# A change to a kernel

A Trainium2 kernel in raw Bass. Each change is traced through the code before it is run; then its result is given, and at the end why.

## The inputs

From the reference program:

~~~python
D_MODEL = 2048
BATCH = 1
SEQ = 256
DEPTH = 2
N_MIXERS = 2
HEAD_DIM = 128
N_QK_HEADS = D_MODEL // HEAD_DIM
N_V_HEADS = 2 * N_QK_HEADS
QK_DIM = N_QK_HEADS * HEAD_DIM
V_DIM = N_V_HEADS * HEAD_DIM
GDN_CONV_DIM = 2 * QK_DIM + V_DIM
GDN_PROJ_DIM = GDN_CONV_DIM + V_DIM + 4 * N_V_HEADS
SHORT_CONV_WIDTH = 5
CHUNK = 64
CONF_WIDTH = 31
FFN_HIDDEN = (8 * D_MODEL + 3 * 256 - 1) // (3 * 256) * 256
N_GDN_LAYERS = (DEPTH + 1) // 2
N_CONF_LAYERS = DEPTH // 2
RMS_EPS = 1e-6
LN_EPS = 1e-5
L2_EPS = 1e-6
kernel_name = "hybrid_gdn_conformer_encoder"
_drawn_inputs = setup_inputs
def setup_inputs(seed: int = 0) -> dict:
    key = jax.random.key(seed)
    ks = iter(jax.random.split(key, 32))
    f32 = jnp.float32
    nrm = lambda shape, s: jax.random.normal(next(ks), shape, f32) * s
    D = D_MODEL
    dt = jnp.exp(jax.random.uniform(next(ks), (N_GDN_LAYERS, 2, N_V_HEADS), f32,
                                    float(np.log(1e-3)), float(np.log(1e-1))))
    return {
        "x": nrm((BATCH, SEQ, D), 1.0),
        "c": nrm((BATCH, D), 1.0),
        "ada_w": nrm((DEPTH, D, 6 * D), 0.5 * D ** -0.5),
        "ada_b": nrm((DEPTH, 6 * D), 0.02),
        "norm_w": 1.0 + nrm((DEPTH, 4, D), 0.1),
        "gdn_in_w": nrm((N_GDN_LAYERS, D, GDN_PROJ_DIM), D ** -0.5),
        "gdn_conv_w": nrm((N_GDN_LAYERS, SHORT_CONV_WIDTH, GDN_CONV_DIM), SHORT_CONV_WIDTH ** -0.5),
        "gdn_A_log": jnp.log(jax.random.uniform(next(ks), (N_GDN_LAYERS, 2, N_V_HEADS), f32, 1.0, 16.0)),
        "gdn_dt_bias": dt + jnp.log(-jnp.expm1(-dt)),
        "gdn_norm_w": 1.0 + nrm((N_GDN_LAYERS, HEAD_DIM), 0.1),
        "gdn_out_w": nrm((N_GDN_LAYERS, V_DIM, D), V_DIM ** -0.5),
        "cf_pw1_w": nrm((N_CONF_LAYERS, D, 2 * D), D ** -0.5),
        "cf_pw1_b": nrm((N_CONF_LAYERS, 2 * D), 0.02),
        "cf_dw_w": nrm((N_CONF_LAYERS, CONF_WIDTH, D), CONF_WIDTH ** -0.5),
        "cf_dw_b": nrm((N_CONF_LAYERS, D), 0.02),
        "cf_ln_w": 1.0 + nrm((N_CONF_LAYERS, D), 0.1),
        "cf_ln_b": nrm((N_CONF_LAYERS, D), 0.02),
        "cf_pw2_w": nrm((N_CONF_LAYERS, D, D), D ** -0.5),
        "cf_pw2_b": nrm((N_CONF_LAYERS, D), 0.02),
        "ffn_in_w": nrm((DEPTH, D, 2 * FFN_HIDDEN), D ** -0.5),
        "ffn_out_w": nrm((DEPTH, FFN_HIDDEN, D), FFN_HIDDEN ** -0.5),
    }
def setup_inputs(seed=0):
    import zlib
    import numpy as np
    out = dict(_drawn_inputs(seed))
    spreads = {}
    factors = {'cf_pw1_b': 5.313, 'cf_dw_b': 3.037, 'cf_ln_b': 5.366, 'cf_pw2_b': 3.136}
    for name, (base, spread) in spreads.items():
        noise = np.random.default_rng([zlib.crc32(name.encode()), seed]).standard_normal(out[name].shape)
        drawn = base * np.exp(spread * noise) if base else spread * noise
        out[name] = __import__('jax').numpy.asarray(drawn.astype(out[name].dtype))
    for name, factor in factors.items():
        out[name] = (out[name] * factor).astype(out[name].dtype)
    return out
~~~

## The kernel

This version passes the check below. Parts that the changes do not touch are left out, as marked.

~~~python
import concourse.bass as bass
from concourse import mybir
from contextlib import ExitStack, contextmanager
P = 128
D = 2048
T = 256
TT = T // P
KC = D // P
NSL = 512
KT = 4
TILE = KT * NSL
HQ, HV = 16, 32
QKV = 2 * HQ * P + HV * P
NQKV = QKV // NSL
VD = HV * P
# ... lines 16 to 19 left out
HID = 5632
GRP = HID // NSL
# ... lines 22 to 24 left out
class Tally:
    def __init__(self, sem, n=0):
        self.sem, self.n, self.off = sem, n, 0
    def inc(self, instruction):
        instruction.then_inc(self.sem, 1)
        self.n += 1
# ... lines 31 to 35 left out
    def loop(self, engine, start, end, per):
        n0 = self.n
        with engine.Fori(start, end) as i:
            self.off = (i - start) * per
            yield i
        assert self.n == n0 + per
        self.n, self.off = n0 + per * (end - start), 0
def build(nc, x_in, c_in, ada_w, ada_b, norm_w, gdn_in_w, gdn_conv_w, gdn_A_log, gdn_dt_bias,
          gdn_norm_w, gdn_out_w, cf_pw1_w, cf_pw1_b, cf_dw_w, cf_dw_b, cf_ln_w, cf_ln_b,
          cf_pw2_w, cf_pw2_b, ffn_in_w, ffn_out_w, out):
    F32, F32R = mybir.dt.float32, mybir.dt.float32r
    ALU = mybir.AluOpType
    ACT = mybir.ActivationFunctionType
# ... lines 49 to 63 stand in the diff
    S_P1 = S_F0 + 6 * GRP
    S_P2 = S_P1 + 8
    S_F1 = S_P2 + 4
    stack = ExitStack()
    with stack:
        def sb(name, shape, dt=F32, at=stack):
            return at.enter_context(nc.sbuf_tensor(name, shape, dt))
        def sem(name):
            return stack.enter_context(nc.semaphore(name))
# ... lines 73 to 83 left out
        wraw = sb("wraw", [P, 4, TILE])
        whi = sb("whi", [P, 2, TILE], F32R)
        wlo = sb("wlo", [P, 2, TILE], F32R)
        ident = sb("ident", [P, P])
        ones = sb("ones", [P, P])
        NV_NORM, NV_ADAB, NV_C, NV_CONV, NV_DW, NV_CF = 0, 128, 320, 336, 656, 1152
        vec = sb("vec", [P, 1232])
        V_PW1B, V_DWB, V_LNW, V_LNB = NV_CF, NV_CF + 32, NV_CF + 48, NV_CF + 64
        cond = sb("cond", [P, KC])
        mod = sb("mod", [P, 12, KC])
        aff = sb("aff", [P, 4, KC])
        cwc = sb("cwc", [P, 4, KC])
        st = sb("st", [P, 8, TT])
        spart = sb("spart", [P, TT, 4])
        epsr = sb("epsr", [P, 3])
        alog = sb("alog", [P, 2, 64])
# ... lines 100 to 102 left out
        aring = sb("aring", [P, 2, D], at=ada_st)
        aacc = sb("aacc", [P, 2, D], at=ada_st)
        p1 = ExitStack()
        hf = sb("hf", [P, 2, 4, T], at=p1)
        p1a = ExitStack()
        stage = sb("stage", [P, 12, P], at=p1a)
        y1 = sb("y1", [P, TT, D], at=p1a)
# ... lines 110 to 115 left out
        kst = sb("kst", [P, 4, T], at=p1)
        ev = sb("ev", [P, 2, TT, NSL], at=p1)
        zw = sb("zw", [P, TT, NSL], at=p1)
        gwb = sb("gwb", [P, 4, P], at=p1)
        kks = sb("kks", [P, 4, TT, 32], at=p1)
        ba = sb("ba", [P, TT, P], at=p1)
        p0 = ExitStack()
        aring0 = sb("aring0", [P, 4, D], at=p0)
        p0.close()
        h_hi = sb("h_hi", [P, KC, T], F32R, at=p1)
        h_lo = sb("h_lo", [P, KC, T], F32R, at=p1)
        p1.close()
        gates = ExitStack()
        bt = sb("bt", [P, 3, TT, P], at=gates)
# ... lines 130 to 132 left out
        tri = sb("tri", [P, 4, P], at=gates)
        gates.close()
        inner = ExitStack()
        skk = sb("skk", [P, 32, 32], at=inner)
        inner.close()
        ada_st.close()
# ... lines 139 to 144 stand in the diff
        p2a = ExitStack()
        t64 = sb("t64", [P, 2, 4, TT, P], at=p2a)
        rv = sb("rv", [P, 2, 2, 4, P], at=p2a)
# ... lines 148 to 156 left out
        dec = sb("dec", [P, 2, 4, 2, 3, P], at=p2a)
        osq = sb("osq", [P, 4, P], at=p2a)
        og = sb("og", [P, 4, P], at=p2a)
# ... lines 160 to 169 stand in the diff
        o_hi = sb("o_hi", [P, HV, T], F32R, at=p2)
        o_lo = sb("o_lo", [P, HV, T], F32R, at=p2)
        yg = sb("yg", [P, TT, D], at=p2)
        dump0 = sb("dump0", [P, NSL], at=p2)
        sb("apart2", [P, 512], at=p2)
        cwb0 = sb("cwb0", [P, D], at=p2)
# ... lines 176 to 202 left out
        psg = stack.enter_context(nc.psum_tensor("psg", [P, 2, TT, NSL], F32))
        pst = stack.enter_context(nc.psum_tensor("pst", [P, 4, T], F32))
        psn = stack.enter_context(nc.psum_tensor("psn", [P, 4, T], F32))
# ... lines 206 to 208 left out
        ps_o = psn[:, 0:2, :].rearrange("p a (b m) -> p (a b) m", m=P)
        ps_oT = psn[:, 2:4, :]
        w_land = [sem(f"w_land{i}") for i in range(4)]
        w_hi = sem("w_hi")
        w_lo = sem("w_lo")
        w_used = sem("w_used")
# ... lines 215 to 226 stand in the diff
        cond_ok = sem("cond_ok")
        sq_ok = sem("sq_ok")
        ms_ok = sem("ms_ok")
        rt_ok = sem("rt_ok")
        rs_ok = sem("rs_ok")
        xn_ok = sem("xn_ok")
        pre_tr = sem("pre_tr")
        hf_v, hf_s = sem("hf_v"), sem("hf_s")
        pre_hi = sem("pre_hi")
        pre_lo = sem("pre_lo")
        aff_ok = sem("aff_ok")
# ... lines 238 to 263 left out
        gw_land = sem("gw_land")
        c_land, skk_land = sem("c_land"), sem("skk_land")
        c_init = sem("c_init")
# ... lines 267 to 314 left out
        gdn_in, gdn_out = gdn_in_w[0], gdn_out_w[0]
        pw1, pw2 = cf_pw1_w[0], cf_pw2_w[0]
        @block.sync
        def _(sp):
            def load_w(g, slot, src, dst=None, unsplit=0, raw=False):
                if raw:
                    sp.wait_ge(w_used, g - 3)
                elif not isinstance(g, int) or g >= 4:
                    sp.wait_ge(w_lo, g - 3 - unsplit)
                sp.dma_start(tile4(wraw[:, slot, :]) if dst is None else dst, src).then_inc(w_land[slot], 16)
            def load_ada(a, ring, flat, k):
# ... lines 326 to 328 left out
                if not isinstance(a, int) or a >= 2:
                    sp.wait_ge(a_used, a - 1)
                sp.dma_start(ring[:, slot, :], ada_w[layer][ds(k * P, P), ds(part * D, D)]).then_inc(a_land[slot], 16)
            load_ada.slot = 0
            def load_ada0(a):
                if a >= 4:
# ... lines 335 to 347 stand in the diff
                sp.dma_start(stage[0:r, 4 + n, :], conv_rows[n * P:n * P + r, :]).then_inc(vec_land, 16)
            dw_rows = cf_dw_w[0].rearrange("k (b p) -> (k b) p", p=P)
            for n in range(4):
                r = min(P, dw_rows.shape[0] - n * P)
                sp.dma_start(stage[0:r, 7 + n, :], dw_rows[n * P:n * P + r, :]).then_inc(vec_land, 16)
            r0 = 0
            for src in (cf_pw1_b, cf_dw_b, cf_ln_w, cf_ln_b):
# ... lines 355 to 370 stand in the diff
                    if j == 2:
                        load_ada(32 + s, aring, (0, 2), s)
# ... lines 373 to 381 left out
            def load_rr(h):
                sp.dma_start(rr[:, :, :].rearrange('p c t -> p (c t)'), d_rr[ds(h, 1)].rearrange("a c t -> (a c t)").partition_broadcast(P)).then_inc(rr_land, 16)
# ... lines 384 to 511 left out
        def _(pe):
            mm = nc.tensor.matmul
            def tr(dst, src):
                return nc.tensor.transpose(dst, src, ident[:, :])
# ... lines 516 to 524 left out
            def tile(g, slot, ps, a_hi, a_lo, kcs, first, last, width=NSL, ready=None):
                pe.wait_ge(w_hi, g + 1 - unsplit[0])
                if ready:
                    pe.wait_ge(*ready)
                for j, kc in enumerate(kcs):
                    wh = whi[:, slot, j * width:(j + 1) * width]
                    for n, a in enumerate((a_hi, a_lo)):
                        for t in range(TT):
                            mm(ps[:, t, 0:width], a[:, kc, t * P:(t + 1) * P], wh,
                               start=first and j + n == 0, stop=False)
                pe.wait_ge(w_lo, g + 1 - unsplit[0])
                for j, kc in enumerate(kcs):
                    wl = wlo[:, slot, j * width:(j + 1) * width]
                    for t in range(TT):
                        i = mm(ps[:, t, 0:width], a_hi[:, kc, t * P:(t + 1) * P], wl, start=False,
                               stop=last and j == len(kcs) - 1)
                i.then_inc(w_used, 1)
            def pre(n, src):
                for q in range(4):
                    if q == 0:
                        pe.wait_ge(xn_ok, TT * (n + 1))
                    if q >= 2:
                        pe.wait_ge((hf_v, hf_s)[q % 2], 2 * n + 1)
                    ps = (pst, psn)[q % 2]
                    for j in range(4):
                        for t in range(TT):
                            i = tr(ps[:, j, t * P:(t + 1) * P], src[:, t, (4 * q + j) * P:(4 * q + j + 1) * P])
                    i.then_inc(pre_tr, 1)
            def fin(a_end, acc):
                pe.wait_ge(a_used, a_end)
# ... lines 555 to 585 stand in the diff
                    if not isinstance(s, int) or s >= 2:
                        pe.wait_ge(conv_done, s - 1)
                    for b in range(4):
                        for t in range(TT):
                            i = tr(pst[:, b, t * P:(t + 1) * P], ev[:, 1 - par, t, b * P:(b + 1) * P])
# ... lines 591 to 598 left out
                if j == 1 and lag2 == "v":
# ... lines 600 to 603 left out
                    vps = psn[:, :, :].rearrange("p (t a) b -> p t (a b)", t=TT)
# ... lines 605 to 608 left out
            def gate_sums():
# ... lines 610 to 618 left out
            def gate_rows():
                pe.wait_ge(c_v, C_ROWT)
                for t in range(TT):
                    i = tr(psn[:, 2, t * P:(t + 1) * P], rowsT[:, t, :])
                i.then_inc(c_p, 1)
            def kk(n):
                pe.wait_ge(kst_land, 16 * (n + 1))
                pe.wait_ge(vb_ev, n + 1)
                for b in range(4):
                    for t in range(TT):
# ... lines 629 to 637 stand in the diff
                    qkv_slice(2 + 2 * i + s, s, True, "n")
            for s in range(10, NQKV):
                if 11 <= s <= 14:
                    pe.wait_ge(kk_ev, 4 * (s - 10))
                qkv_slice(s, s % 2, True, "v")
                if s < 14:
                    kk(s - 10)
            def z_slice(z, par, lag1=False, lag2=None, first=False):
                S = S_Z + z
                pe.wait_ge(ps_read, S - 1)
# ... lines 648 to 866 left out
        def _(dve):
            tt, ts, stt = nc.vector.tensor_tensor, nc.vector.tensor_scalar, nc.vector.scalar_tensor_tensor
            unsplit = [0]
            def lo(g, j):
                dve.wait_ge(w_hi, g + 1 - unsplit[0])
                tt(wlo[:, j % 2, :], wraw[:, j % 4, :], whi[:, j % 2, :].bitcast(F32), SUB).then_inc(w_lo, 1)
            def ada(a, par, ring, acc, k, first=False):
                dve.wait_ge(a_land[par], 8 * (a - 2 * KC - par) + 16)
                c = cond[:, ds(k, 1)]
                if first:
                    ts(acc, ring[:, par, :], c, None, MUL).then_inc(a_used, 1)
                else:
                    dve.wait_ge(a_used, a)
                    stt(acc, ring[:, par, :], c, acc, MUL, ADD).then_inc(a_used, 1)
# ... lines 881 to 884 left out
            def pre(n, xn, hi, lo_, hfb, mods, low0, weights=None):
                dve.wait_ge(mod_ok, mods)
                stt(aff[:, n, :], mod[:, 3 * n + 1, :], 1.0, vec[:, NV_NORM + 2 * n * KC:NV_NORM + (2 * n + 1) * KC],
                    ADD, MUL).then_inc(aff_ok, 1)
                for t in range(TT):
                    dve.wait_ge(sq_ok, TT * n + t + 1)
                    r = st[:, 2 * n, t:t + 1]
                    ts(r, r, 1.0 / D, RMS_EPS, MUL, ADD).then_inc(ms_ok, 1)
                    dve.wait_ge(rt_ok, TT * n + t + 1)
                    nc.vector.reciprocal(r, r).then_inc(rs_ok, 1)
                    dve.wait_ge(rs_ok, TT * n + t + 1)
                    ts(xn[:, t, :], x[:, t, :], r, None, MUL).then_inc(xn_ok, 1)
                dve.wait_ge(aff_ok, n + 1)
                if hi is None:
                    for q in (0, 2):
                        dve.wait_ge(pre_tr, 4 * n + q + 1)
                        for j in range(4):
                            kc = 4 * q + j
                            i = ts(hfb[:, kc, :], pst[:, j, :], aff[:, n, kc:kc + 1], mod[:, 3 * n, kc:kc + 1], MUL, ADD)
                        i.then_inc(hf_v, 1)
                    return
                def low(q):
                    dve.wait_ge((hf_v, hf_s)[q % 2], 2 * n + q // 2 + 1)
                    dve.wait_ge(pre_hi, (0, 4, 8, 8)[n] + q + 1)
                    tt(lo_[:, 4 * q:4 * q + 4, :], hfb[:, q % 2], hi[:, 4 * q:4 * q + 4, :].bitcast(F32),
                       SUB).then_inc(pre_lo, 1)
                for q in (0, 2):
                    dve.wait_ge(pre_tr, 4 * n + q + 1)
                    if q:
                        dve.wait_ge(pre_lo, low0 + 1)
                    for j in range(4):
                        kc = 4 * q + j
                        i = ts(hfb[:, 0, j, :], pst[:, j, :], aff[:, n, kc:kc + 1], mod[:, 3 * n, kc:kc + 1], MUL, ADD)
                    i.then_inc(hf_v, 1)
                    if q == 0 and weights:
                        weights()
                    low(q // 2)
                low(2)
                low(3)
            def post_col(n, j, yb, cw):
                dve.wait_ge(yq_ok, 8 * n + 2 * j + 2)
                yj = yb[:, :, j * NSL:(j + 1) * NSL]
                tt(yj, yj, cw[:, j * NSL:(j + 1) * NSL].unsqueeze(1).broadcast_to([P, TT, NSL]), MUL).then_inc(yc_ok, 1)
            def post(n, yb, cw):
                r = st[:, 2 * n + 1, :]
                dve.wait_ge(yq_ok, 8 * (n + 1))
                nc.vector.tensor_reduce(r, spart[:, :, :], axis=AX, op=ADD).then_inc(yr_ok, 1)
                dve.wait_ge(yr_ok, 3 * n + 1)
                ts(r, r, 1.0 / D, RMS_EPS, MUL, ADD).then_inc(yr_ok, 1)
                post_col(n, 3, yb, cw)
                dve.wait_ge(yrt_ok, n + 1)
                nc.vector.reciprocal(r, r).then_inc(yr_ok, 1)
                dve.wait_ge(yr_ok, 3 * n + 3)
                dve.wait_ge(yc_ok, 4 * (n + 1))
                for t in range(TT):
                    stt(x[:, t, :], yb[:, t, :], st[:, 2 * n + 1, t:t + 1], x[:, t, :], MUL, ADD).then_inc(x_up, 1)
            def cw_col(n, mods):
# ... lines 942 to 973 stand in the diff
                return ap.rearrange("p (d h v) -> p d v h", d=2, v=2)
            def dv(ap):
# ... lines 976 to 986 stand in the diff
                pr.inc(stt(bt[:, 2].rearrange(flat), bt[:, 0].rearrange(flat), 0.0, bt[:, 1].rearrange(flat), MIN, SUB))
                pr.wait(dve)
                pr.inc(tt(bt[:, 2, :, 64:128], bt[:, 2, :, 64:128], alog[:, 0:1, :].broadcast_to([P, TT, 64]), MUL))
                assert pr.n == C_G
            def gate_c():
                incl = psn[:, 0, 0:P].rearrange("p (t c) -> p t c", t=TT)
# ... lines 993 to 1002 left out
            def gate_d():
# ... lines 1004 to 1006 left out
            def decay():
                dve.wait_ge(s_land, 16)
                dve.wait_ge(sq_ok, TT)
# ... lines 1010 to 1029 left out
            taps = Tally(tap)
            def conv(s, par, blocks):
# ... lines 1032 to 1035 left out
                for n, k in enumerate((2, 0, 1, 3, 4)):
                    off = k - 2
                    a, b = max(0, -off), T - max(0, off)
                    if n:
                        dve.wait_ge(tap, taps.at())
                    for blk in blocks:
                        w = vec[:, ds(NV_CONV + k * (QKV // P) + 4 * s + blk, 1)]
                        src, dst = pst[:, blk, a + off:b + off], cv[:, par, blk, a:b]
                        if n == 0:
                            i = ts(dst, src, w, None, MUL)
                        else:
                            i = stt(dst, src, w, dst, MUL, ADD)
                        if n == 4 and blk == 3:
                            i.then_inc(conv_done, 1)
                        else:
                            taps.inc(i)
# ... lines 1052 to 1064 stand in the diff
                    extra[1]()
                lo(g + 2, G_QKV + 2)
                if lag:
                    conv(s - 1, 1 - par, (1, 2))
                if extra[2]:
                    extra[2]()
                lo(g + 3, G_QKV + 3)
                if lag:
# ... lines 1073 to 1084 stand in the diff
                if n < 2:
                    decay_kk((2 * n, 2 * n + 1))
                elif n < 4:
                    conv(NQKV - 1, 1, (2 * n - 4, 2 * n - 3))
                if n == 4:
                    assert pr.n == C_DEC
# ... lines 1091 to 1363 left out
        def _(act):
            av = nc.scalar.activation
            def hi(g, j):
                act.wait_ge(w_land[j % 4], 4 * (g - j % 4) + 16)
                if not isinstance(g, int) or g >= 2:
                    act.wait_ge(w_used, g - 1)
                av(whi[:, j % 2, :], wraw[:, j % 4, :], ACT.Copy).then_inc(w_hi, 1)
            dump = psg[:, :, :, :].rearrange("p a b n -> p (a b n)")
            def squares(n, ready):
                for t in range(TT):
                    act.wait_ge(*ready(t))
                    if n or t:
# ... lines 1376 to 1382 stand in the diff
                for t in range(TT):
                    if 8 * n + 2 * j + t:
# ... lines 1385 to 1387 left out
                    av(dump_at, yb[:, t, j * NSL:(j + 1) * NSL], ACT.Square, accum_out=spart[:, t, j:j + 1]
                       ).then_inc(yq_ok, 1)
            def out_root(n):
                act.wait_ge(yr_ok, 3 * n + 2)
                av(st[:, 2 * n + 1, :], st[:, 2 * n + 1, :], ACT.Sqrt).then_inc(yrt_ok, 1)
            def pre(n, hi_, hfb, low0):
                act.wait_ge(aff_ok, n + 1)
                def odd(q):
                    act.wait_ge(pre_tr, 4 * n + q + 1)
                    if q == 3 and hi_ is not None:
                        act.wait_ge(pre_lo, low0 + 2)
                    for j in range(4):
                        kc = 4 * q + j
                        i = av(hfb[:, kc, :] if hi_ is None else hfb[:, 1, j, :], psn[:, j, :], ACT.Identity, bias=mod[:, 3 * n, kc:kc + 1],
                               scale=aff[:, n, kc:kc + 1])
                    i.then_inc(hf_s, 1)
                def high(q):
                    act.wait_ge((hf_v, hf_s)[q % 2], 2 * n + q // 2 + 1)
                    av(hi_[:, 4 * q:4 * q + 4, :], hfb[:, q % 2], ACT.Copy).then_inc(pre_hi, 1)
                odd(1)
                if hi_ is None:
                    odd(3)
                    return
                high(0)
                high(1)
# ... lines 1413 to 1425 stand in the diff
                av(sv[:, :, :], cv[:, par, :, :], ACT.Silu).then_inc(silu_done, 1)
                act.wait_ge(silu_done, s + 1)
                act.wait_ge(nrm_done, s)
                av(sq[:, :, :], sv[:, :, :], ACT.Square).then_inc(l2sq_done, 1)
            def v_silu(s, par):
# ... lines 1431 to 1433 left out
                av(sv[:, :, :], cv[:, par, :, :], ACT.Silu).then_inc(silu_done, 1)
            def qk_log(s):
                act.wait_ge(nrm_done, s + 1)
                act.wait_ge(kn_ready, s)
                av(rn[:, :, :], psn[:, :, :], ACT.Ln, bias=epsr[:, 0:1]).then_inc(ln_done, 1)
            def qk_norm(s):
                act.wait_ge(ln_done, s + 1)
                av(rn[:, :, :], rn[:, :, :], ACT.Exp, scale=-0.5).then_inc(rn_done, 1)
            def v_back(s):
                act.wait_ge(vb_done, s - 7)
                act.wait_ge(kn_out, 16 * s)
# ... lines 1445 to 1451 stand in the diff
            def z_evac(z, par):
                act.wait_ge(w_used, G_Z + 4 * z + 4)
                act.wait_ge(ps_read, S_Z + z)
                if isinstance(z, int) and z < 2:
                    act.wait_ge(tr_done, 15 + z)
                else:
                    act.wait_ge(zw_done, z - 1)
# ... lines 1459 to 1465 stand in the diff
                            f()
            def qkv_slice(s, par, kind, kk=None):
                def a0():
                    (qk_silu if kind == "n" else v_silu)(s - 2, par)
                def a1():
                    evac(s - 1, 1 - par)
                    if kk is not None:
                        kk_evac(kk)
                a_slice(G_QKV + 4 * s, G_QKV, False, a0 if kind else None, a1,
                        (lambda: (qk_norm if kind == "n" else v_back)(s - 2)) if kind else None,
                        (lambda: qk_log(s - 2)) if kind == "n" else None)
            def kk_evac(n):
# ... lines 1478 to 1481 left out
                for q in range(4):
                    r = slice(32 * q, 32 * q + 32)
                    av(kks[r, :, :, :], blocks[r, :, :, r], ACT.Copy).then_inc(kk_ev, 1)
            pr = Tally(c_s)
            def gate_a():
                bt1 = bt[:, 1].rearrange("p a b -> p (a b)")
                act.wait_ge(c_v, 3)
                pr.inc(av(bt1, bt[:, 0].rearrange("p a b -> p (a b)"), ACT.Abs))
                pr.wait(act)
                pr.inc(av(bt1, bt1, ACT.Exp, scale=-1.0))
                pr.wait(act)
                pr.inc(av(bt1, bt1, ACT.Ln, bias=epsr[:, 2:3]))
                pr.inc(av(alog[:, 0, :], alog[:, 0, :], ACT.Exp))
            def gate_b():
                act.wait_ge(c_v, 4)
# ... lines 1497 to 1504 stand in the diff
            act.wait_ge(c_v, C_SUB)
            sflat = sdec[:, :, :, :].rearrange("p c i j -> p (c i j)")
            pr.inc(av(sflat, sflat, ACT.Exp))
            assert pr.n == 7
            for s in range(10, NQKV):
                qkv_slice(s, s % 2, "v", s - 11 if 11 <= s <= 14 else None)
# ... lines 1511 to 1517 left out
            def step(h, par, M=True, A=True, B=True, C=True):
                b = h - 1
                def first_half(o):
                    act.wait_ge(y_done, 2 * b + o + 1)
                    for d in range(2):
                        q = slice(0, 64) if d == 0 else slice(64, P)
                        av(yh[q, 2 * d:2 * d + 2, :], ps_a[q, 2 * d:2 * d + 2, :], ACT.Copy).then_inc(yc_done, 1)
                def solution(o):
                    act.wait_ge(u_done, 2 * b + o + 1)
                    av(uu[:, o, :, :], ps_a, ACT.Copy).then_inc(uc_done, 1)
# ... lines 1528 to 1672 left out
            av(lnst[:, 1, :], lnst[:, 1, :], ACT.Sqrt).then_inc(ln_s, 1)
            for q in range(4):
                act.wait_ge(ln_v, 8 + q)
                if q >= 2:
                    act.wait_ge(pre_lo, 8 + q - 1)
                for j in range(4):
                    kc = 4 * q + j
                    i = av(hf3[:, q % 2, j, :], dwo[:, kc, :], ACT.Silu, bias=vec[:, V_LNB + kc:V_LNB + kc + 1],
                           scale=vec[:, V_LNW + kc:V_LNW + kc + 1])
                i.then_inc(ln_s, 1)
                act.wait_ge(ln_s, 6 + 2 * q)
                av(h_hi3[:, 4 * q:4 * q + 4, :], hf3[:, q % 2], ACT.Copy).then_inc(ln_s, 1)
# ... lines 1685 to 1691 left out
            out_squares(2, 3, y, sg4[:, 0:2, :].rearrange("p a t -> p (a t)"), (ps_read, S_F1))
            hi(G_F1 + 1, G_F1 + 1)
            out_root(2)
            squares(3, lambda t: (x_up, 5 + t))
            pre(3, h_hi3, hf3, 12)
            ffn(1, G_F1, S_F1)
# ... lines 1698 to 1709 stand in the diff
            pool.wait_ge(pre_lo, 4)
            pr.inc(ms(tri[:, :, :], 1.0))
            pr.wait(pool)
            for n, (sign, op) in enumerate(((1, ALU.is_ge), (-1, ALU.is_gt), (-1, ALU.is_ge), (1, ALU.is_gt))):
                pr.inc(sel(out=tri[:, n, :], in_=tri[:, n, :], compare_op=op, fill=0.0, base=0,
                           pattern=[[sign, P]], channel_multiplier=-sign))
# ... lines 1716 to 1722 left out
            with pool.Fori(0, 8) as s:
                pool.wait_ge(rn_done, s + 1)
                pool.wait_ge(kn_out, 16 * s)
                nc.gpsimd.tensor_tensor(kn[:, :, :], sv[:, :, :], rn[:, :, :], MUL).then_inc(kn_ready, 1)
# ... lines 1727 to 1732 left out
            def store_z(z, par):
                pool.wait_ge(ps_read, S_Z + z + 1)
# ... lines 1735 to 1773 left out
            for d in range(2):
                for kind in range(2):
                    for seg in (0, 2):
                        m, sign = masks[:, d, kind, seg, :], 1 - 2 * d
                        pr.inc(sel(out=m, in_=m, compare_op=ALU.is_gt if kind == 0 else ALU.is_ge, fill=0.0, base=0,
                                   pattern=[[sign, P]], channel_multiplier=-sign))
# ... lines 1780 to 1857 left out
~~~

## The check

Each version is built for the chip and then run in the instruction-level simulator with its race detector on. The run must end, and the outputs must be finite and agree with the reference within bounds. A version can fail by a data race, a semaphore race, a deadlock, NaN or inf, wrong values, a read of memory that it has not written, or a refusal by the build. The simulator fills memory that was never written with NaN and refuses most reads of bytes that still belong to an earlier tile. The race detector takes semaphore waits and drains, with what follows from them, as order. Queue order serves between TensorE's matmuls and transposes, except in the row-tile case below; on another engine it does not order a compute instruction's write after an earlier compute instruction's read, whatever the distance. It also counts as data races, when nothing orders them, two engines on one PSUM bank and 32-partition quadrant, reads included; two matmuls from different row tiles of one tiling mode into one bank and quadrant; and two Pool instructions in which different Q7 cores both read or both write the same 16 partitions, the cores being counted from each operand's start partition. A wait on an engine's compute instruction covers its earlier compute instructions. Most reads of SBUF or PSUM bytes last written under another tensor's name are refused, padding included.

## Change 1, to the kernel above

~~~diff
--- before.py
+++ after.py
@@ -49,15 +49,14 @@
     AX = mybir.AxisListType.X
     ds = bass.ds
     MUL, ADD, SUB, MIN = ALU.mult, ALU.add, ALU.subtract, ALU.min
-    G_BA = 0
-    G_QKV = 1
+    G_QKV = 0
     G_Z = G_QKV + 4 * NQKV
     G_GO = G_Z + 4 * NZ
     G_F0 = G_GO + 8 * 4
     G_P1 = G_F0 + 12 * GRP
     G_P2 = G_P1 + 4 * 8
     G_F1 = G_P2 + 4 * 4
-    S_QKV = 1
+    S_QKV = 0
     S_Z = S_QKV + NQKV
     S_GO = S_Z + NZ
     S_F0 = S_GO + 4
@@ -139,6 +138,10 @@
         inner = ExitStack()
         sinv = sb("sinv", [P, 4, 32, 32], at=inner)
         inner.close()
+        xT = x[:, :, :].rearrange("p t (k n) -> p (t k) n", n=T)
+        wba = ev[:, :, :, :].rearrange("p a t n -> p (a t n)")
+        baT = ba[:, :, :].rearrange("p t c -> p (t c)")
+        crow = kst[0:KC, 0, 0:P]
         sdec = x[:, :, :].rearrange("p t (c i j) -> p (t c) i j", c=2, i=32)
         stmp = skk[:, :, :].rearrange("p (c a) j -> p c (a j)", c=4)
         p2 = ExitStack()
@@ -160,10 +163,9 @@
         oms = sb("oms", [P, 3, 4], at=p2a)
         free_slot = wraw[:, (G_GO + 3) % 4, :].rearrange("p (a b c m) -> p a b c m", a=2, b=4, c=TT)
         wt = free_slot[:, 0]
-        assert (G_GO + 1) % 4 == 2 and (G_GO + 3) % 4 == 0
         uu = free_slot[:, 1].rearrange("p b c m -> p (b c m)").rearrange("p (o c m) -> p o c m", o=2, c=4)
-        rr = wraw[:, 2, :].rearrange("p (c t) -> p c t", t=T)
-        inv = wraw[:, 3, :].rearrange("p (s t m) -> p s t m", s=8, t=TT)
+        rr = wraw[:, (G_GO + 1) % 4, :].rearrange("p (c t) -> p c t", t=T)
+        inv = wraw[:, (G_GO + 2) % 4, :].rearrange("p (s t m) -> p s t m", s=8, t=TT)
         sb("apart", [P, 756], at=p2a)
         oT = sb("oT", [P, HV, T], at=p2a)
         p2a.close()
@@ -215,12 +217,15 @@
         ps_read = sem("ps_read")
         a_land = [sem(f"a_land{i}") for i in range(2)]
         a0_land = [sem(f"a0_land{i}") for i in range(4)]
-        a_zero = sem("a_zero")
         a_used = sem("a_used")
         a_fin = sem("a_fin")
         mod_ok = sem("mod_ok")
         init = sem("init")
         vec_land = sem("vec_land")
+        crow_land, crow_tr = sem("crow_land"), sem("crow_tr")
+        xt_ok = sem("xt_ok")
+        wba_land = sem("wba_land")
+        ba_done, ba_T, ba_tr = sem("ba_done"), sem("ba_T"), sem("ba_tr")
         x_land = sem("x_land")
         vec_tr = sem("vec_tr")
         vec_ok = sem("vec_ok")
@@ -335,13 +340,14 @@
                     sp.wait_ge(a_used, a - 3)
                 sp.dma_start(aring0[:, a % 4, :], ada_w[0][a % KC * P:(a % KC + 1) * P, a // KC * D:(a // KC + 1) * D]
                              ).then_inc(a0_land[a % 4], 16)
-            sp.wait_ge(init, 1)
+            sp.dma_start(crow, c_in.rearrange("a (k p) -> (a k) p", p=P)).then_inc(crow_land, 16)
+            for a in range(4):
+                load_ada0(a)
+            sp.wait_ge(init, 3)
             for r0, src in ((0, norm_w.rearrange("l n (k p) -> (l n k) p", p=P)),
                             (1, ada_b[0:1].rearrange("a (k p) -> (a k) p", p=P)),
-                            (2, ada_b[1:2].rearrange("a (k p) -> (a k) p", p=P)),
-                            (3, c_in.rearrange("a (k p) -> (a k) p", p=P))):
+                            (2, ada_b[1:2].rearrange("a (k p) -> (a k) p", p=P))):
                 sp.dma_start(stage[0:src.shape[0], r0, :], src).then_inc(vec_land, 16)
-            sp.dma_start(x[:, :, :], x_in[0].rearrange("(t p) d -> p t d", p=P)).then_inc(x_land, 16)
             conv_rows = gdn_conv_w[0].rearrange("k (b p) -> (k b) p", p=P)
             for n in range(3):
                 r = min(P, conv_rows.shape[0] - n * P)
@@ -355,16 +361,17 @@
                 s = src.rearrange("a (k p) -> (a k) p", p=P)
                 sp.dma_start(stage[r0:r0 + s.shape[0], 11, :], s).then_inc(vec_land, 16)
                 r0 += s.shape[0]
-            for j in range(4):
-                sp.dma_start(gwb[:, j, :], gdn_norm_w[0].partition_broadcast(P)).then_inc(gw_land, 16)
-            sp.dma_start(alog[:, 0, :], gdn_A_log[0].rearrange("a b -> (a b)").partition_broadcast(P)).then_inc(c_land, 16)
-            sp.dma_start(alog[:, 1, :], gdn_dt_bias[0].rearrange("a b -> (a b)").partition_broadcast(P)).then_inc(c_land, 16)
-            for a in range(4):
-                load_ada0(a)
-            load_w(G_BA, 0, gdn_in[:, QKV + VD:QKV + VD + P].rearrange("(j p) n -> p j n", p=P),
-                   wraw[:, 0, :].rearrange("p (j n) -> p j n", n=P))
+            sp.dma_start(x[:, :, :], x_in[0].rearrange("(t p) d -> p t d", p=P)).then_inc(x_land, 16)
             for a in range(4, 2 * KC):
                 load_ada0(a)
+                if a == 16:
+                    for j in range(4):
+                        sp.dma_start(gwb[:, j, :], gdn_norm_w[0].partition_broadcast(P)).then_inc(gw_land, 16)
+                    for n, src in enumerate((gdn_A_log, gdn_dt_bias)):
+                        sp.dma_start(alog[:, n, :], src[0].rearrange("a b -> (a b)").partition_broadcast(P)).then_inc(c_land, 16)
+                if a == 20:
+                    sp.dma_start(wba.rearrange("p (j n) -> p j n", n=P),
+                                 gdn_in[:, QKV + VD:QKV + VD + P].rearrange("(j p) n -> p j n", p=P)).then_inc(wba_land, 16)
             def load_qkv(s):
                 for j in range(4):
                     load_w(G_QKV + 4 * s + j, (G_QKV + j) % 4, rows4(gdn_in, j * KT * P, s * NSL))
@@ -555,31 +562,63 @@
                 for kc in range(KC):
                     i = mm(psn[:, 0, kc:kc + 1], acc[:, kc * P:(kc + 1) * P], ones[:, 0:1], start=True, stop=True)
                 i.then_inc(a_fin, 1)
+            pe.wait_ge(init, 2)
+            pe.wait_ge(crow_land, 16)
+            nc.tensor.transpose(psn[:, 3, 0:KC], crow, ident[0:KC, 0:KC]).then_inc(crow_tr, 1)
             pe.wait_ge(init, 4)
-            pe.wait_ge(vec_land, 16 * 15)
+            pe.wait_ge(vec_land, 16 * 14)
+            pe.wait_ge(sq_ok, 2)
             vps = psg[:, :, :, :].rearrange("p a b n -> p (a b n)")
             for n in range(12):
-                i = tr(vps[:, n * P:(n + 1) * P], stage[:, n, :])
+                if n != 3:
+                    i = tr(vps[:, n * P:(n + 1) * P], stage[:, n, :])
             i.then_inc(vec_tr, 1)
-            fin(16, aacc[:, 0, :])
+            pe.wait_ge(xn_ok, TT)
+            pe.wait_ge(cond_ok, 1)
+            for q in range(4):
+                if q >= 2:
+                    pe.wait_ge(xt_ok, q - 1)
+                for j in range(4):
+                    for t in range(TT):
+                        i = tr((pst, psn)[q % 2][:, j, t * P:(t + 1) * P], y1[:, t, (4 * q + j) * P:(4 * q + j + 1) * P])
+                i.then_inc(pre_tr, 1)
+            pe.wait_ge(xt_ok, 4)
+            fin(KC, aacc[:, 0, :])
             pe.wait_ge(mod_ok, 1)
-            fin(32, aacc[:, 1, :])
-            pe.wait_ge(mod_ok, 2)
-            pe.wait_ge(vec_ok, 1)
-            pre(0, y1)
-            pe.wait_ge(pre_lo, 4)
-            pe.wait_ge(sq_ok, 2)
-            tile(G_BA, 0, psg[:, 0], h_hi, h_lo, range(KC), True, True, width=P)
-            def qkv_slice(s, par, lag1, lag2, after2=None):
+            pe.wait_ge(a_used, 2 * KC - 1)
+            last = 2 * KC - 1
+            for kc in range(KC):
+                if kc == 0:
+                    pe.wait_ge(a0_land[last % 4], 16 * (last // 4 + 1))
+                i = mm(psn[:, 0, kc:kc + 1], aring0[:, last % 4, kc * P:(kc + 1) * P], cond[:, KC - 1:KC], start=True, stop=False)
+                if kc == KC - 1:
+                    i.then_inc(a_used, 1)
+                i = mm(psn[:, 0, kc:kc + 1], aacc[:, 1, kc * P:(kc + 1) * P], ones[:, 0:1], start=False, stop=True)
+            i.then_inc(a_fin, 1)
+            def gate_cols():
+                pe.wait_ge(wba_land, 16)
+                pe.wait_ge(mod_ok, 2)
+                for kc in range(KC):
+                    if kc % 4 == 0:
+                        pe.wait_ge((hf_v, hf_s)[kc // 4 % 2], kc // 8 + 1)
+                    i = mm(psn[:, 0, :], wba[:, kc * P:(kc + 1) * P], xT[:, kc, :], start=kc == 0, stop=kc == KC - 1)
+                i.then_inc(ba_done, 1)
+            def gate_turn():
+                pe.wait_ge(ba_T, 1)
+                for t in range(TT):
+                    i = tr(psn[:, 1, t * P:(t + 1) * P], baT[:, t * P:(t + 1) * P])
+                i.then_inc(ba_tr, 1)
+            def qkv_slice(s, par, lag1, lag2, after={}):
                 S = S_QKV + s
                 for j in range(4):
                     if j == 0 and (not isinstance(S, int) or S >= 2):
                         pe.wait_ge(ps_read, S - 1)
                     tile(G_QKV + 4 * s + j, (G_QKV + j) % 2, psg[:, (1 + par) % 2], h_hi, h_lo,
-                         range(4 * j, 4 * j + 4), j == 0, j == 3)
+                         range(4 * j, 4 * j + 4), j == 0, j == 3,
+                         ready=(pre_lo, j + 1) if isinstance(s, int) and s == 0 else None)
                     lags(s, par, j, lag1, lag2)
-                    if j == 2 and after2:
-                        after2()
+                    if j in after:
+                        after[j]()
             def lags(s, par, j, lag1, lag2):
                 if j == 0 and lag1:
                     pe.wait_ge(ps_read, S_QKV + s)
@@ -629,9 +668,8 @@
                         k = kst[:, b, t * P:(t + 1) * P]
                         i = mm(psn[:, b, t * P:(t + 1) * P], k, k, start=True, stop=True)
                 i.then_inc(kk_done, 1)
-            qkv_slice(0, 0, False, None, gate_sums)
-            gate_rows()
-            qkv_slice(1, 1, True, None)
+            qkv_slice(0, 0, False, None, {1: gate_cols, 2: gate_turn})
+            qkv_slice(1, 1, True, None, {0: gate_sums, 1: gate_rows})
             pe.wait_ge(c_v, C_ROWS)
             with pe.Fori(0, 4) as i:
                 for s in range(2):
@@ -942,32 +980,46 @@
                 dve.wait_ge(mod_ok, mods)
                 stt(cwc[:, n, :], mod[:, 3 * n + 2, :], 1.0,
                     vec[:, NV_NORM + (2 * n + 1) * KC:NV_NORM + (2 * n + 2) * KC], ADD, MUL).then_inc(cwc_ok, 1)
-            dve.wait_ge(vec_tr, 1)
-            vps = psg[:, :, :, :].rearrange("p a b n -> p (a b n)")
-            for n, (at, w) in enumerate(((0, 128), (128, 96), (224, 96), (320, 16), (336, 128), (464, 128), (592, 64),
-                                         (656, 128), (784, 128), (912, 128), (1040, 112), (1152, 80))):
-                i = nc.vector.tensor_copy(vec[:, at:at + w], vps[:, n * P:n * P + w])
-            i.then_inc(vec_ok, 1)
-            for n in range(2):
-                nc.vector.memset(aacc[:, n, :], 0.0).then_inc(a_zero, 1)
             dve.wait_ge(cond_ok, 1)
-            dve.wait_ge(a_zero, 2)
             for n in range(2):
                 for k in range(KC):
                     a = KC * n + k
+                    if a == 2 * KC - 1:
+                        break
+                    if a == 12:
+                        for t in range(TT):
+                            dve.wait_ge(rt_ok, t + 1)
+                            nc.vector.reciprocal(st[:, 0, t:t + 1], st[:, 0, t:t + 1]).then_inc(rs_ok, 1)
                     dve.wait_ge(a0_land[a % 4], 16 * (a // 4 + 1))
-                    if k:
+                    if k == 0:
+                        ts(aacc[:, n, :], aring0[:, a % 4, :], cond[:, k:k + 1], None, MUL).then_inc(a_used, 1)
+                    else:
                         dve.wait_ge(a_used, a)
-                    stt(aacc[:, n, :], aring0[:, a % 4, :], cond[:, k:k + 1], aacc[:, n, :], MUL, ADD).then_inc(a_used, 1)
+                        stt(aacc[:, n, :], aring0[:, a % 4, :], cond[:, k:k + 1], aacc[:, n, :], MUL, ADD).then_inc(a_used, 1)
+            dve.wait_ge(vec_ok, 1)
             mod_add(1, 0)
             mod_add(2, 1)
-            pre(0, y1, h_hi, h_lo, hf, 2, 0)
-            nc.vector.memset(aacc[:, 0, :], 0.0).then_inc(a_zero, 1)
-            lo(0, 0)
-            lo(1, 1)
-            dve.wait_ge(w_used, 1)
-            nc.vector.tensor_copy(ba[:, :, :], psg[:, 0, :, 0:P]).then_inc(ps_read, 1)
-            dve.wait_ge(a_zero, 3)
+            dve.wait_ge(mod_ok, 2)
+            stt(aff[:, 0, :], mod[:, 1, :], 1.0, vec[:, NV_NORM:NV_NORM + KC], ADD, MUL).then_inc(aff_ok, 1)
+            dve.wait_ge(aff_ok, 1)
+            def scaled(q):
+                for j in range(4):
+                    kc = 4 * q + j
+                    i = ts(xT[:, kc, :], xT[:, kc, :], aff[:, 0, kc:kc + 1], mod[:, 0, kc:kc + 1], MUL, ADD)
+                i.then_inc(hf_v, 1)
+            def low(q):
+                dve.wait_ge((hf_v, hf_s)[q % 2], q // 2 + 1)
+                dve.wait_ge(pre_hi, q + 1)
+                tt(h_lo[:, 4 * q:4 * q + 4, :], xT[:, 4 * q:4 * q + 4, :], h_hi[:, 4 * q:4 * q + 4, :].bitcast(F32),
+                   SUB).then_inc(pre_lo, 1)
+            scaled(0)
+            scaled(2)
+            low(0)
+            lo(G_QKV, G_QKV)
+            low(1)
+            lo(G_QKV + 1, G_QKV + 1)
+            low(2)
+            low(3)
             pr = Tally(c_v)
             flat = "p a b -> p (a b)"
             def dvh(ap):
@@ -976,11 +1028,15 @@
                 return ap.rearrange("p (d v) h -> p d v h", d=2)
             def gate_a():
                 dve.wait_ge(c_land, 32)
-                dve.wait_ge(ps_read, 1)
-                pr.inc(nc.vector.tensor_copy(bt[:, 0, :, 0:64], ba[:, :, 0:64]))
-                pr.inc(tt(bt[:, 0, :, 64:128], ba[:, :, 64:128], alog[:, 1:2, :].broadcast_to([P, TT, 64]), ADD))
+                dve.wait_ge(ba_tr, 1)
+                bap = psn[:, 1, :].rearrange("p (t c) -> p t c", t=TT)
+                pr.inc(nc.vector.tensor_copy(bt[:, 0, :, 0:64], bap[:, :, 0:64]))
+                pr.inc(tt(bt[:, 0, :, 64:128], bap[:, :, 64:128], alog[:, 1:2, :].broadcast_to([P, TT, 64]), ADD))
                 pr.wait(dve)
                 pr.inc(ts(bt[:, 0, :, 64:128], bt[:, 0, :, 64:128], -1.0, None, MUL))
+            def gate_t():
+                dve.wait_ge(ba_done, 1)
+                nc.vector.tensor_copy(baT, psn[:, 0, :]).then_inc(ba_T, 1)
             def gate_b():
                 dve.wait_ge(c_s, 4)
                 pr.wait(dve)
@@ -1052,13 +1108,15 @@
             def qkv_slice(s, par, lag, extra=()):
                 g = G_QKV + 4 * s
                 extra = extra or (None,) * 4
-                if not (isinstance(s, int) and s == 0):
+                start = isinstance(s, int) and s == 0
+                if not start:
                     lo(g, G_QKV)
-                ada(32 + s, par, aring, aacc[:, 0, :], s)
+                ada(32 + s, par, aring, aacc[:, 0, :], s, first=start)
                 for f in extra[0:1]:
                     if f:
                         f()
-                lo(g + 1, G_QKV + 1)
+                if not start:
+                    lo(g + 1, G_QKV + 1)
                 if lag:
                     conv(s - 1, 1 - par, (0,))
                 if extra[1]:
@@ -1073,12 +1131,13 @@
                     conv(s - 1, 1 - par, (3,))
                 if extra[3]:
                     extra[3]()
-            gate_a()
-            qkv_slice(0, 0, False, (None, gate_b, None, gate_c))
-            qkv_slice(1, 1, True, (gate_d, None, None, decay))
-            with taps.loop(dve, 0, 7, 2 * 19) as i:
+            qkv_slice(0, 0, False, (None, gate_t, gate_a, None))
+            qkv_slice(1, 1, True, (gate_b, gate_c, gate_d, None))
+            qkv_slice(2, 0, True, (None, None, None, decay))
+            qkv_slice(3, 1, True)
+            with taps.loop(dve, 0, 6, 2 * 19) as i:
                 for s in range(2):
-                    qkv_slice(2 + 2 * i + s, s, True)
+                    qkv_slice(4 + 2 * i + s, s, True)
             left = list(range(31))
             for n in range(4 * NZ):
                 lo(G_Z + n, G_Z + n)
@@ -1376,7 +1435,7 @@
                         act.wait_ge(sq_ok, TT * n + t)
                     av(dump, x[:, t, :], ACT.Square, accum_out=st[:, 2 * n, t:t + 1]).then_inc(sq_ok, 1)
                 for t in range(TT):
-                    act.wait_ge(ms_ok, TT * n + t + 1)
+                    act.wait_ge(ms_ok, TT * (n - 1) + t + 1)
                     av(st[:, 2 * n, t:t + 1], st[:, 2 * n, t:t + 1], ACT.Sqrt).then_inc(rt_ok, 1)
             def out_squares(n, j, yb, dump_at, ready):
                 act.wait_ge(*ready)
@@ -1413,13 +1472,45 @@
                 high(2)
                 odd(3)
                 high(3)
+            act.wait_ge(crow_tr, 1)
+            av(cond[:, :], psn[:, 3, 0:KC], ACT.Silu).then_inc(cond_ok, 1)
             act.wait_ge(init, 7)
-            act.wait_ge(vec_ok, 1)
-            av(cond[:, :], vec[:, NV_C:NV_C + KC], ACT.Silu).then_inc(cond_ok, 1)
-            squares(0, lambda t: (x_land, 16))
-            pre(0, h_hi, hf, 0)
-            hi(0, 0)
-            hi(1, 1)
+            act.wait_ge(x_land, 16)
+            for t in range(TT):
+                av(dump, x[:, t, :], ACT.Square, accum_out=st[:, 0, t:t + 1]).then_inc(sq_ok, 1)
+                act.wait_ge(sq_ok, t + 1)
+            for t in range(TT):
+                av(st[:, 0, t:t + 1], st[:, 0, t:t + 1], ACT.Sqrt, scale=1.0 / D, bias=epsr[:, 1:2]).then_inc(rt_ok, 1)
+            act.wait_ge(vec_tr, 1)
+            for n, (at, w) in enumerate(((0, 128), (128, 96), (224, 96), (320, 0), (336, 128), (464, 128), (592, 64),
+                                         (656, 128), (784, 128), (912, 128), (1040, 112), (1152, 80))):
+                if w:
+                    i = av(vec[:, at:at + w], dump[:, n * P:n * P + w], ACT.Copy)
+            i.then_inc(vec_ok, 1)
+            for t in range(TT):
+                act.wait_ge(rs_ok, t + 1)
+                av(y1[:, t, :], x[:, t, :], ACT.Copy, scale=st[:, 0, t:t + 1]).then_inc(xn_ok, 1)
+            for q in range(4):
+                act.wait_ge(pre_tr, q + 1)
+                av(xT[:, 4 * q:4 * q + 4, :], (pst, psn)[q % 2][:, :, :], ACT.Copy).then_inc(xt_ok, 1)
+            hi(G_QKV, G_QKV)
+            act.wait_ge(aff_ok, 1)
+            act.wait_ge(xt_ok, 4)
+            def scaled(q):
+                for j in range(4):
+                    kc = 4 * q + j
+                    i = av(xT[:, kc, :], xT[:, kc, :], ACT.Identity, bias=mod[:, 0, kc:kc + 1], scale=aff[:, 0, kc:kc + 1])
+                i.then_inc(hf_s, 1)
+            def high(q):
+                act.wait_ge((hf_v, hf_s)[q % 2], q // 2 + 1)
+                av(h_hi[:, 4 * q:4 * q + 4, :], xT[:, 4 * q:4 * q + 4, :], ACT.Copy).then_inc(pre_hi, 1)
+            high(0)
+            scaled(1)
+            high(1)
+            hi(G_QKV + 1, G_QKV + 1)
+            scaled(3)
+            high(2)
+            high(3)
             def qk_silu(s, par):
                 act.wait_ge(conv_done, s + 1)
                 act.wait_ge(kn_ready, s)
@@ -1445,7 +1536,10 @@
                 av(kn[:, :, :], psn[:, :, :], ACT.Copy).then_inc(vb_ev, 1)
             def evac(s, par):
                 act.wait_ge(w_used, G_QKV + 4 * s + 4)
-                act.wait_ge(ps_read, S_QKV + s)
+                if not isinstance(s, int) or s:
+                    act.wait_ge(ps_read, S_QKV + s)
+                else:
+                    act.wait_ge(ba_done, 1)
                 if not isinstance(s, int) or s >= 2:
                     act.wait_ge(tr_done, s - 1)
                 av(ev[:, par, :, :], psg[:, (1 + par) % 2, :, :], ACT.Copy).then_inc(ps_read, 1)
@@ -1459,7 +1553,7 @@
                 av(ev[:, par, :, :], psg[:, (1 + par) % 2, :, :], ACT.Silu).then_inc(ps_read, 1)
             def a_slice(g, g0, first, after0, after1, after3, after2=None):
                 for j in range(4):
-                    if j or not first:
+                    if j > 1 or not first:
                         hi(g + j, g0 + j)
                     for n, f in ((0, after0), (1, after1), (2, after2), (3, after3)):
                         if j == n and f:
@@ -1497,8 +1591,8 @@
                 for t in range(TT):
                     pr.inc(av(beta[:, t].rearrange("p (d v) h -> p d v h", d=2),
                               bt[:, 2, t, 0:64].rearrange("p (d h v) -> p d v h", d=2, v=2), ACT.Exp))
-            a_slice(G_QKV, G_QKV, True, None, gate_a, None, gate_b)
-            qkv_slice(1, 1, None)
+            a_slice(G_QKV, G_QKV, True, None, None, gate_a)
+            a_slice(G_QKV + 4, G_QKV, False, gate_b, lambda: evac(0, 0), None)
             with act.Fori(0, 4) as i:
                 for s in range(2):
                     qkv_slice(2 + 2 * i + s, s, "n")
@@ -1698,12 +1792,12 @@
         @block.gpsimd
         def _(pool):
             ms, sel = nc.gpsimd.memset, nc.gpsimd.affine_select
+            ms(ident[:, :], 0.0).then_inc(init, 1)
+            pool.wait_ge(init, 1)
+            sel(out=ident[:, :], in_=ident[:, :], compare_op=ALU.not_equal, fill=1.0, base=0,
+                pattern=[[-1, P]], channel_multiplier=1).then_inc(init, 1)
             ms(stage[:, :, :], 0.0).then_inc(init, 1)
             ms(ones[:, :], 1.0).then_inc(init, 1)
-            ms(ident[:, :], 0.0).then_inc(init, 1)
-            pool.wait_ge(init, 3)
-            sel(out=ident[:, :], in_=ident[:, :], compare_op=ALU.not_equal, fill=1.0, base=0,
-                pattern=[[-1, P]], channel_multiplier=1).then_inc(init, 1)
             for n, e in enumerate((L2_EPS, RMS_EPS, 1.0)):
                 ms(epsr[:, n:n + 1], e).then_inc(init, 1)
             pr = Tally(c_init)
~~~

### Trace

**Step 1. Inventory.**
- Constants: `G_BA` goes, so `G_QKV` and `S_QKV` move from 1 to 0.
- Views: `xT` over `x`, `wba` over `ev`, `baT` over `ba`, `crow` over `kst`; `rr`, `inv` and `free_slot` follow `G_GO`.
- Semaphores: `a_zero` goes; `crow_land`, `crow_tr`, `xt_ok`, `wba_land`, `ba_done`, `ba_T`, `ba_tr` come.
- SP: `crow` and four ada loads first, `init` 3, 14 vec loads, `wba` at a=20.
- PE: crow transpose, vec transposes without n=3, y1 transposes, the last ada row by matmul, `gate_cols`, `gate_turn`, moved gate calls.
- DVE: no zeroing, 31 ada steps, reciprocals at a=12, new scale/low order, gates and decay later, loop of 6.
- ACT: cond from PSUM, root with scale and bias, vec copies, y1, `xT`, new high order, `evac(0)` waits on `ba_done`.
- Pool: `ident` first.

**Step 2. Init and the c row.** Pool increments: ident 1, select 2, stage 3, ones 4, epsr 5 to 7. SP waits 3 before `stage`, PE waits 2 for `ident` and 4 before using `ones`, ACT waits 7 before `epsr`. The crow transpose has [16,128] in, identity [16,16], out [128,16] in `psn[:, 3]`; all shapes fit. ACT reads it after `crow_tr`. PE's next write of psn follows `cond_ok`, which closes the bank and the row-tile question.

**Step 3. Vec.** Loads: 3 + 3 + 4 + 4 = 14, matching `16 * 14`. ACT dumps squares over all four psg banks; PE waits `sq_ok` 2 before writing three of them, and ACT copies after `vec_tr`. Width 0 skips `vec[320:336]`; cond no longer reads it. DVE waits `vec_ok` before `mod_add`.

**Step 4. Norm statistics and the x overlay.** ACT writes `st[:, 0, t]`, waits `sq_ok` up to 2, then takes roots in place (`rt_ok` 1, 2). DVE at a=12 waits them, giving `rs_ok` 1, 2. SP issued x before ada row 4, so a=12 cannot starve it. Does ACT overwrite x after its own reads with only queue order? The y1 copies raise `xn_ok` to 2, PE waits that, and ACT writes `xT` after `pre_tr`: ordered through PE. For q=2 and 3 PE waits `xt_ok` 1 and 2, so pst and psn are free.

Later calls: `ms_ok` gets nothing at n=0, and n=1 waits `TT * (n - 1) + t + 1` = 1, 2. `rt_ok`, `rs_ok`, `xn_ok` have 2 each, `pre_tr` 4, `hf_v` and `hf_s` 2 each, `pre_hi` and `pre_lo` 4: what n≥1 expects.

**Step 5. Ada accumulation.** a=0: `ts` writes, `a_used` 1. a=16 starts the second row, `a_used` 17, and a=17 waits 17. a=30 gives 31, then the break. PE waits 31 and `a0_land[3]` 16·8 = 128, the eighth load of slot 3. Per column the first matmul has `start=True` and the second adds; the next column's start clears bits of finished columns only. The Trainium skill's PSUM page says `first_mm` clears bits, not data, so earlier columns stay.

PE makes `a_used` 32 before `a_fin` 2. DVE's 33rd increment follows `mod_add(2, 1)`, which the printed `mod_ok` 2 wait covers, though its body is left out. SP's a=32 and 33 wait 31 and 32: no mixed counting. `ada(32, first=True)` overwrites `aacc[:, 0]` after PE has read it.

h_hi and h_lo lie over aring0. ACT's `high(0)` waits `hf_v`, behind `mod_ok` 2, thus behind PE's read of slot 3.

**Step 6. Scaling.** DVE touches `xT` behind `mod_ok`, hence behind `xt_ok` 4 through PE; ACT waits `xt_ok` 4 itself. `low(1)` needs `hf_s` 1 and `pre_hi` 2. ACT order is high 0, scaled 1, high 1, `hi(1)`, scaled 3, high 2, high 3; DVE order is scaled 0 and 2, low 0, `lo(0)`, low 1, `lo(1)`, low 2, low 3. No cycle appears: `hi(0)` precedes the `aff_ok` wait and needs only its weight load. Tile j of slice 0 waits `pre_lo` j+1, matching its kcs.

**Step 7. Gates in slice 0.** After tile 1, `gate_cols` waits `wba_land`, `mod_ok` 2 and the four scale counts: hf_v 1, hf_s 1, hf_v 2, hf_s 2. Output [128,256] fp32 fits half a bank. DVE's `gate_t` waits `ba_done`, copies and raises `ba_T`, then `lo(2)`. PE runs tile 2 and writes `psn[:, 1]` only after `ba_T`, so the shared bank has one user at a time. `gate_a` waits `ba_tr`, then `lo(3)` lets tile 3 go. Its `tt` has one PSUM input, which is legal. ACT reaches `gate_a` after `hi(3)`, which needs `w_used` 2. It closes.

**Step 8. Slice 1.** DVE: `lo(4)`, `ada(33)`, `gate_b` (c_s 4 from ACT). SP's ada 33 stands behind g=6, whose load waits `w_lo` 3, already given in slice 0. ACT: `hi(4)`, `gate_b` (c_v 4), `hi(5)`, `evac(0)`. PE tile 4 needs `lo(4)`; its lag waits `ps_read` 1 from `evac(0)`, which needs `w_used` 4 and `ba_done`, so `wba` is free before `ev` is overwritten. `gate_sums` and `gate_c` follow conv block 0; `gate_rows`, tile 6 and `gate_d` follow `lo(6)`. The bodies of the sums and `gate_d` are left out, but their relative order is kept. PE then waits `C_ROWS`; by the names this is `gate_d`, not decay.

**Step 9. Decay and counts.** Decay, now in slice 2, writes `sdec` over `xT`. Its `sq_ok` wait alone no longer covers the readers. PE's read is covered by `ba_done` in `gate_t`, ACT's by `pre_hi` 4 in `low(3)`, and DVE's own by `pre_lo` 4, PE tile 3, `w_used`, then `hi(6)` and `lo(6)`. It closes. The load behind `s_land` is left out.

The loop runs s=4,5 first, 8,9 at i=2 and 14,15 last, 38 taps per trip. `ps_read`: s=2 waits 1, and slice s's lag waits s.

**Step 10. Slots.** G_Z = 64, G_GO = 96, so rr takes slot 1, inv slot 2, free slot 3; previously 2, 3, 0 with `G_GO` at 1 mod 4. The whole ring rotates by one. g=5: `w_land[1]` waits 4·4+16 = 32, its second load. Psg halves still alternate by `par`.

**Step 11. Remaining bytes.** `crow` is read before kst's real loads, far later. `hf` is no longer written at n=0, and `gates` bytes are written before use. Stage is reused behind `vec_ok`.

**Step 12. Weighing.** No printed fault remains. The riskiest access is decay's write over `xT`, closed by `ba_done` with `pre_hi` and the `w_hi` chain. Left open are the hidden load for `s_land` and any unseen slot constants. The forecast is a pass.

Verdict before the run: it passes the check (chance of passing: 82 in 100).

### Result

The version passed the check. It also gave the right result on a Trainium2 chip.

## Why change 1 passed

A near version failed with a data race:

~~~text
RaceCondition: Single-core race (core 0)
READ(hf) without proper synchronization with prior op WRITE(tri) which is Pool instruction #13, but this READ is only synchronized with Pool instructions through #12.
Prior Instruction I-14263 :  PL Memset wait:S[pre_lo]>=4 out=[dt.float32@tri_set:[[512, 128], [1, 512]]] mode=Const constant=1065353216  update:S[c_init]++1
Current Instruction I-1607 :  PE Matmult wait:S[hf_s]>=2 out=[dt.float32@psn_set:[[1024, 128], [1, 256]]] in=[dt.float32@x_set+3072:[[4096, 128], [1, 256]], dt.float32@hf_set+1536:[[2048, 128], [1, 128]]] start_tensor_calc=False stop_tensor_calc=False tile_size=(128, 128) tile_position=(0, 0) 
~~~

From that version to this one:

~~~diff
--- before.py
+++ after.py
@@ -140,5 +140,5 @@
         inner.close()
         xT = x[:, :, :].rearrange("p t (k n) -> p (t k) n", n=T)
-        wba = hf[:, :, :, :].rearrange("p a b t -> p (a b t)")
+        wba = ev[:, :, :, :].rearrange("p a t n -> p (a t n)")
         baT = ba[:, :, :].rearrange("p t c -> p (t c)")
         crow = kst[0:KC, 0, 0:P]
@@ -1539,4 +1539,6 @@
                 if not isinstance(s, int) or s:
                     act.wait_ge(ps_read, S_QKV + s)
+                else:
+                    act.wait_ge(ba_done, 1)
                 if not isinstance(s, int) or s >= 2:
                     act.wait_ge(tr_done, s - 1)
~~~

The riskiest choice is where `wba` lies, because `gate_cols` reads it late. That read runs on PE after tile 1, while `low` on DVE can already have raised `pre_lo` to 4.

In the near version `wba` lay over `hf`. The message pairs Pool's `tri` memset, which waits only for `pre_lo` 4, with a PE matmul waiting for `hf_s` 2 and reading `hf_set+1536`. That offset is 12·128, so it is `gate_cols` at kc 12; `x_set+3072` is 12·256, the same kc. `pre_lo` 4 shows that the four `low` calls are done; it says nothing about this PE read. The rule is the checker's: a write and another engine's access to the same bytes need an order from waits or drains. Before the change, `hf` had its last n=0 reader in the fourth `low`, so `pre_lo` 4 was enough there.

Here `wba` is a view of `ev`, and its reported overlap with `tri` is gone. The next printed writer of `ev` is `evac(0)`. It waits for `ba_done`, raised by the last `gate_cols` matmul. It also waits for `w_used` 4, raised by tile 3, later on PE than `gate_cols`; by the stated check, a wait on an engine's compute instruction covers its earlier compute instructions. So the added `ba_done` wait is likely a second cover, and the move to `ev` the actual cure. Keeping the move without that wait: not run.

The trace in hindsight. Step 8 decided the `wba` bytes, with "needs `w_used` 4 and `ba_done`, so `wba` is free before `ev` is overwritten". Step 11 only asserted "`gates` bytes are written before use"; it did not ask which earlier readers Pool's `tri` memset, released by `pre_lo` 4, must follow, and that is where the near version broke. Step 12 ranked `sdec` over `xT` as riskiest instead.

Steps 5, 8 and 9 lean on left-out bodies: `mod_add`, `gate_sums`, `gate_d`, `decay` and the load behind `s_land`. In step 8, `gate_sums` following conv block 0 and `gate_rows` following `lo(6)` are not shown by printed lines: PE issues `gate_sums` right after tile 4 and its transposes, and `gate_rows` after tile 5, where its printed wait is for `C_ROWT`. In the simulator the pass shows no fault from the left-out bodies or the unseen slot constants, but it does not show those two orders; the chip run, reported separately, was right.

To carry over. When a change lends a buffer's bytes to a new operand, list every later writer of those bytes under any overlaid name, on every engine, and check that the count it waits for covers the new reader and not just the old one.
